# A change to a kernel

A Trainium2 kernel in raw Bass. Each change is traced through the code before it is run; then its result is given, and at the end why.

## The inputs

From the reference program:

~~~python
D_MODEL = 1024
BATCH = 1
SEQ = 512
DEPTH = 2
MEM_LEN = 256
D_FF = 2816
FFN_RES = 0.5
EPS = 1e-6
MIX_W = D_MODEL
CONV_W = D_MODEL // 4
CONV_LEN = 3
HG_HEAD_DIM = 64
HG_W = 3 * D_MODEL // 8
HG_HEADS = HG_W // HG_HEAD_DIM
HG_EXP_CLIP = 80.0
RW_HEAD_DIM = 64
RW_W = MIX_W - CONV_W - HG_W
RW_HEADS = RW_W // RW_HEAD_DIM
RW_DECAY_RANK = 64
RW_A_RANK = 64
RW_G_RANK = 128
RW_PROJ = 3 * RW_W + RW_DECAY_RANK + RW_A_RANK + RW_G_RANK
RW_SPLITS = (RW_W, 2 * RW_W, 3 * RW_W, 3 * RW_W + RW_DECAY_RANK, 3 * RW_W + RW_DECAY_RANK + RW_A_RANK)
RW_DECAY_SCALE = 0.606531
RW_GN_EPS = 64e-5
CONV_PROJ = 3 * CONV_W
HG_PROJ = 4 * HG_W
IN_W = CONV_PROJ + HG_PROJ + RW_PROJ
CHUNK = 64
XA_HEADS = 4
XA_HEAD_DIM = D_MODEL // XA_HEADS
DEPTH_2 = 1
A_HEADS = 4
A_QK_DIM = 64
A_V_DIM = 2 * A_QK_DIM
B_HEADS = 4
B_HEAD_DIM = 64
DILATED_PATTERNS = ((128, 1), (512, 4), (2048, 16))
DILATED_BLK = 128
C_HEADS = 4
C_HEAD_DIM = 64
IDX_HEADS = 8
IDX_DIM = 64
TOPK_MAX = 256
def setup_inputs(seed=0):
    out = dict(first_inputs(seed))
    for name, value in second_inputs(seed + 1).items():
        if name != "x":
            out[name + "_2"] = value
    return out
def setup_inputs(seed=0):
    import zlib
    import numpy as np
    out = dict(_drawn_inputs(seed))
    spreads = {}
    factors = {'conv_b': 3.071,
     'hgrn_lb_logits': 6.726,
     'hgrn_norm': 4.168,
     'rwkv_k_k': 6.96,
     'rwkv_ln_w': 4.694,
     'xattn_norm': 8.0,
     'mem_norm': 7.561,
     'ffn2_norm': 3.686,
     'lam_q1_2': 5.905,
     'lam_k1_2': 5.002,
     'norm_mem_2': 5.256,
     'norm_memkv_2': 3.691,
     'conv_b_2': 11.724,
     'lam_q2_2': 3.824,
     'lam_k2_2': 3.001}
    for name, (base, spread) in spreads.items():
        noise = np.random.default_rng([zlib.crc32(name.encode()), seed]).standard_normal(out[name].shape)
        drawn = base * np.exp(spread * noise) if base else spread * noise
        out[name] = jnp.asarray(drawn.astype(out[name].dtype))
    for name, factor in factors.items():
        out[name] = (out[name] * factor).astype(out[name].dtype)
    return out
~~~

## The kernel

This version passes the check below. Parts that the changes do not touch are left out, as marked.

~~~python
from contextlib import ExitStack, contextmanager
import math
import numpy as np
import concourse.bass as bass
from concourse import mybir
F32 = mybir.dt.float32
F32R = mybir.dt.float32r
I32 = mybir.dt.int32
ALU = mybir.AluOpType
ACT = mybir.ActivationFunctionType
AX = mybir.AxisListType
P = 128
D = 1024
S = 512
L = 2
MEM = 256
DFF = 2816
KD = D // P
KF = DFF // P
C = 64
NCH = S // C
# ... lines 22 to 26 left out
RING = 5
KEPT = 3
# ... lines 29 to 64 left out
    two = lambda m: np.concatenate([m, m], 0).astype(np.float32)
# ... lines 66 to 77 left out
def reach():
# ... lines 79 to 87 left out
    count = (dist <= 128).astype(int) + (dist % 4 == 0) + (dist % 16 == 0)
# ... lines 89 to 91 left out
def stage(nc, *signals):
    with ExitStack() as held:
        sems = [held.enter_context(nc.semaphore(name)) for name in signals]
        with nc.Block(no_gpsimd_drain=True) as block:
            yield (block, *sems)
        first, last = min(s.num for s in sems), max(s.num for s in sems)
        nc.all_engine_barrier(sems_to_clear=range(first, last + 1))
def chain(engine, sem):
    count = [0]
    def link(instruction):
        instruction.then_inc(sem, 1)
        count[0] += 1
        engine.wait_ge(sem, count[0])
# ... lines 105 to 107 left out
class Core:
    def __init__(self, nc, held):
        self.nc = nc
        at = (nc.sbuf_base + 31) // 32 * 32
# ... lines 112 to 116 left out
        self.xa = sb("xa_hi", [P, KD, S], at, F32R), sb("xa_lo", [P, KD, S], at + KD * kb2, F32R)
        self.spare = sb("spare", [P, 2 * KD * S], at)
# ... lines 119 to 126 left out
        self.ring, self.w_hi, self.w_lo = [], [], []
# ... lines 128 to 158 left out
        self.ps = held.enter_context(nc.psum_tensor("ps", [P, 8, 512], F32))
        self.loaded = [held.enter_context(nc.semaphore(f"loaded{j}")) for j in range(RING)]
        self.n_loaded = [0] * RING
# ... lines 162 to 168 stand in the diff
        at = self.layer * NV1 + VEC1[name][0] + k
        return self.vec1[:, at:at + 1]
# ... lines 171 to 174 left out
    def load_block(self, sp, j, block):
        rows, row, width = block
        sp.dma_start(self.ring[j][:, 0:width], rows[row]).then_inc(self.loaded[j], 16)
# ... lines 178 to 181 left out
def rms_norm(core, src, gain, n_tok=S, dst=None, parts=None):
# ... lines 183 to 186 left out
    with stage(nc, "squared", "summed", "rooted", "inverted", "scaled", "upper", "lower") as (
            block, squared, summed, rooted, inverted, scaled, upper, lower):
        @block.scalar
        def _(act):
            for k in range(KD):
                act.activation(sq[:, k * n_tok:(k + 1) * n_tok], src(k), ACT.Square).then_inc(squared, 1)
            act.wait_ge(summed, 1)
            act.activation(root, core.ps[:, 0, 0:n_tok], ACT.Sqrt, bias=core.eps(), scale=1.0 / D).then_inc(rooted, 1)
            if parts:
                for k in range(KD):
                    act.wait_ge(scaled, k + 1)
                    act.activation(parts[0][:, k, :], whole[:, k, :], ACT.Copy).then_inc(upper, 1)
        @block.tensor
        def _(pe):
            for k in range(KD):
                pe.wait_ge(squared, k + 1)
                last = pe.matmul(core.ps[:, 0, 0:n_tok], core.c("ones"), sq[:, k * n_tok:(k + 1) * n_tok],
                                 start=(k == 0), stop=(k == KD - 1))
            last.then_inc(summed, 1)
        @block.vector
        def _(dve):
            dve.wait_ge(rooted, 1)
            dve.reciprocal(root, root).then_inc(inverted, 1)
            dve.wait_ge(inverted, 1)
            for k in range(KD):
                to = whole[:, k, :] if parts else dst(k)
                dve.scalar_tensor_tensor(to, src(k), gain(k), root, ALU.mult, ALU.mult).then_inc(scaled, 1)
            if parts:
                for k in range(KD):
                    dve.wait_ge(upper, k + 1)
                    dve.tensor_tensor(parts[1][:, k, :], whole[:, k, :], parts[0][:, k, :].bitcast(F32),
                                      ALU.subtract).then_inc(lower, 1)
class Stream:
    def __init__(self, core, halved, parted, used):
# ... lines 221 to 226 stand in the diff
            last = {j: max((n for n, at in enumerate(self.slot) if at == j), default=j - RING) for j in range(part.slots)}
            j = min(last, key=last.get)
            self.before.append(last[j])
            self.slot.append(j)
            self.plan.append(block)
        return part
    def sync(self, sp, then=(), aside=None):
        core, total = self.core, len(self.plan)
        self.values += core.ahead
        for n in range(len(core.ahead), total):
            if aside is not None:
# ... lines 238 to 240 left out
            self.values.append(core.load_block(sp, self.slot[n], self.plan[n]))
        core.ahead = []
        for j, block in enumerate(then):
# ... lines 244 to 266 stand in the diff
            if ready is not None:
                ready(k)
            x_hi, x_lo = x(k)
            hi, lo = core.w_hi[j][:, k * P:(k + 1) * P], core.w_lo[j][:, k * P:(k + 1) * P]
# ... lines 271 to 298 left out
        self.core, self.sems = core, dict(zip(names, sems))
        self.stream = Stream(core, self["halved"], self["parted"], self["used"])
# ... lines 301 to 307 left out
class Norm:
    def __init__(self, phase, gain, parts, constants=None):
        self.phase, self.gain, self.parts, self.constants = phase, gain, parts, constants
# ... lines 311 to 314 left out
    def scalar(self, act, k):
        ph, core = self.phase, self.phase.core
# ... lines 317 to 319 left out
        act.activation(self.parts[0][:, k, :], core.resid[:, k, :], ACT.Copy, scale=self.gain(k)).then_inc(ph["upper"], 1)
    def vector(self, dve, k):
        ph, core = self.phase, self.phase.core
# ... lines 323 to 328 left out
        dve.wait_ge(ph["upper"], self.base + k + 1)
        dve.scalar_tensor_tensor(self.parts[1][:, k, :], core.resid[:, k, :], self.gain(k),
                                 self.parts[0][:, k, :].bitcast(F32), ALU.mult, ALU.subtract).then_inc(ph["lower"], 1)
    def tensor_sum(self, pe):
        ph, core = self.phase, self.phase.core
# ... lines 334 to 338 left out
        ph, core = self.phase, self.phase.core
# ... lines 340 to 342 left out
        ph, core = self.phase, self.phase.core
# ... lines 344 to 348 left out
class TwoNorms(Norm):
# ... lines 350 to 353 left out
        self.columns = phase.core.small[:, 104:108]
    def scalar(self, act, k):
        super().scalar(act, k)
        ph, core = self.phase, self.phase.core
# ... lines 358 to 361 left out
        ph, core = self.phase, self.phase.core
# ... lines 363 to 371 left out
        ph, core = self.phase, self.phase.core
# ... lines 373 to 375 left out
        ph, core = self.phase, self.phase.core
# ... lines 377 to 382 left out
        ph, core = self.phase, self.phase.core
# ... lines 384 to 386 left out
        ph, core = self.phase, self.phase.core
        act.wait_ge(ph["step"], 2)
        act.activation(core.total2, core.total2, ACT.Sqrt, bias=core.eps(),
                       scale=1.0 / D).then_inc(ph["rooted2"], 1)
    def scalar_columns(self, act):
        ph = self.phase
        act.wait_ge(ph["lined_up"], 1)
        act.activation(self.columns, ph.core.ps[:, 7, 0:4], ACT.Copy).then_inc(ph["columned"], 1)
    def vector_root(self, dve):
        ph, core = self.phase, self.phase.core
# ... lines 397 to 404 left out
        ph, core = self.phase, self.phase.core
# ... lines 406 to 411 left out
        core = self.phase.core
# ... lines 413 to 431 left out
    def __init__(self, phase, its_blocks, banks, norm=None):
        self.phase, self.core, self.blocks, self.banks, self.norm = phase, phase.core, its_blocks, banks, norm
# ... lines 434 to 462 left out
class Gated(Part):
# ... lines 464 to 471 left out
        ph = self.phase
# ... lines 473 to 481 left out
        ph, p = self.phase, self.base + i // 2
# ... lines 483 to 489 left out
    def rest(self, dve, p):
        ph, k = self.phase, p - self.base
        dve.wait_ge(ph["hid_upper"], p + 1)
        dve.tensor_tensor(self.core.hid_lo[:, k, :], self.prod[:, p % 2, :], self.core.hid_hi[:, k, :].bitcast(F32),
                          ALU.subtract).then_inc(ph["hidden"], 1)
    def vector(self, dve, i):
        ph, core, p = self.phase, self.core, self.base + i // 2
        self.done(dve, i)
        ps = core.ps[:, self.bank(i), :]
# ... lines 499 to 510 left out
class ConvGated(Part):
    def __init__(self, phase, its_blocks, norm, x, first_half):
# ... lines 513 to 519 left out
        spare = self.core.spare
# ... lines 521 to 526 left out
        ph = self.phase
# ... lines 528 to 534 left out
        ph, n = self.phase, self.base + i
# ... lines 536 to 550 left out
    def upper(self, act, p):
        ph = self.phase
        act.wait_ge(ph["whole"], p + 1)
        act.activation(self.core.hid_hi[:, p - self.base // 2, :], self.prod[:, p % 2, :],
                       ACT.Copy).then_inc(ph["hid_upper"], 1)
    def taps(self, dve, i):
        ph, n = self.phase, self.base + i
# ... lines 558 to 567 left out
    def rest(self, dve, p):
        ph, core, k = self.phase, self.core, p - self.base // 2
        dve.wait_ge(ph["hid_upper"], p + 1)
        dve.tensor_tensor(core.hid_lo[:, k, :], self.prod[:, p % 2, :], core.hid_hi[:, k, :].bitcast(F32),
                          ALU.subtract).then_inc(ph["hidden"], 1)
    def vector(self, dve, i):
        ph, core, n = self.phase, self.core, self.base + i
# ... lines 575 to 591 left out
    def __init__(self, phase, its_blocks, k_tiles, x, scale, then=None, banks=(4, 5, 6), source=None, first_banks=None):
# ... lines 593 to 596 left out
        ph = self.phase
# ... lines 598 to 612 left out
        ph, core = self.phase, self.core
# ... lines 614 to 621 left out
class Project(Part):
    def __init__(self, phase, its_blocks, banks, norm, x, dst, n_tok=S, source=None, first_banks=None, root=None, known=None):
        super().__init__(phase, its_blocks, banks, norm)
        self.x, self.dst, self.n_tok, self.source, self.first_banks = x, dst, n_tok, source, first_banks
        self.root, self.known, self.told = phase.core.root[:, :] if root is None else root, known, "projected"
        self.base = phase.take(self.told, self.n)
    def tensor_all(self, pe, aside=None):
        ph, ring = self.phase, len(self.banks)
        for i in range(self.n):
            if i >= ring:
                pe.wait_ge(ph[self.told], self.base + i - ring + 1)
# ... lines 633 to 645 left out
class Values(Part):
    def __init__(self, phase, its_blocks, x, tok_tiles, dst, bank_of, columns, columned, first_banks=None):
        super().__init__(phase, its_blocks, ())
        self.columns, self.columned = columns, columned
        self.x, self.tok_tiles, self.dst, self.bank_of, self.first_banks = x, tok_tiles, dst, bank_of, first_banks
        self.base = phase.take("copied", 2 * tok_tiles)
    def tensor_all(self, pe):
        ph, core = self.phase, self.core
        for n in range(self.n):
            g, b = divmod(n, 4)
# ... lines 656 to 662 stand in the diff
                    x_hi, x_lo = [x[:, 2 * b + k, t * P:(t + 1) * P] for x in self.x]
                    hi, lo = (a[slot][:, k * 512:(k + 1) * 512] for a in (core.w_hi, core.w_lo))
                    pe.matmul(out, x_hi, hi, start=(b + k == 0), stop=False)
# ... lines 666 to 681 left out
class MixIn(Project):
    slots, AHEAD, LORA = 3, 2, 3
    def __init__(self, phase, io, layer, norm, first_banks):
        core = phase.core
# ... lines 686 to 709 left out
        ph, core = self.phase, self.core
# ... lines 711 to 747 left out
    def scalar_aside(self, act, i, link):
        ph, core = self.phase, self.core
# ... lines 750 to 773 left out
        if i >= 18:
# ... lines 775 to 778 left out
            act.activation(self.z[n % 2][:, 1:S + 1], p, ACT.Copy, scale=self.vec("mu", ORDER[i] - RR)).then_inc(
# ... lines 780 to 804 left out
        ph, p = self.phase, self.core.big[:, ORDER[i], :]
# ... lines 806 to 812 left out
        ph, core, p = self.phase, self.core, self.core.big
# ... lines 814 to 843 left out
                dve.tensor_tensor_scan(three(self.b)[:, m], core.c("runs"), three(self.t2)[:, m], 0.0, ALU.mult,
                                       ALU.add).then_inc(ph["cum"], 1)
# ... lines 846 to 881 left out
class Recurrence:
    TURN_V, TURN_K, SCORES, UPDATES, INSIDE, ACROSS = 9, 10, 11, 12, 24, 25
    def __init__(self, phase, mix):
        core = phase.core
        self.phase, self.core, self.mix = phase, core, mix
# ... lines 887 to 893 left out
        self.att, self.kv, self.o = u[8], u[3].rearrange("p (f c) -> p f c", c=NCH), three(u[2])
        self.falls, self.state = u[0], u[7]
    def level(self, i):
        n, late = divmod(i - self.SCORES, 2)
        return (n, late) if 0 <= n <= len(LEVELS) else (None, None)
    def out_at(self, m, h, c):
        at = (4 * m + c // 2) % 8 * C
        return self.core.ps[half(h), 4 + c % 2 + m // 2 * 2, at:at + C]
    def tensor(self, pe, i):
        ph, ps = self.phase, self.core.ps
# ... lines 904 to 916 left out
        n, late = self.level(i)
# ... lines 918 to 944 left out
        if i == self.ACROSS:
            pe.wait_ge(ph["h_inside"], 1)
            state = self.state.rearrange("p (m e c) -> p m e c", m=3, c=NCH)
# ... lines 948 to 955 left out
    def scalar(self, act, i):
        ph, ps = self.phase, self.core.ps
# ... lines 958 to 965 left out
        n, late = self.level(i)
# ... lines 967 to 970 left out
        if i == self.ACROSS + 1:
            for m in range(3):
                act.wait_ge(ph["h_crossed"], 2 if m < 2 else 3)
                dst = self.o[:, m, :].rearrange("p (q r t) -> p r q t", r=2, t=C)
# ... lines 975 to 978 left out
        ph, size = self.phase, LEVELS[n]
# ... lines 980 to 987 left out
        ph = self.phase
# ... lines 989 to 994 left out
        ph, ps = self.phase, self.core.ps
# ... lines 996 to 1005 left out
        for bank in range(4):
# ... lines 1007 to 1010 left out
    def vector(self, dve, i, link):
        ph = self.phase
        n, late = self.level(i)
# ... lines 1014 to 1019 left out
        row = lambda a, m: a[:, m * S:(m + 1) * S]
# ... lines 1021 to 1031 left out
    def blank(self, pool):
        ph = self.phase
# ... lines 1034 to 1039 left out
        core, big = phase.core, phase.core.big
        self.phase, self.core, self.mix = phase, core, mix
# ... lines 1042 to 1053 left out
        ph, core, ps, mix = self.phase, self.core, self.core.ps, self.mix
# ... lines 1055 to 1097 left out
        ph = self.phase
# ... lines 1099 to 1113 left out
        ph, core, ps, mix = self.phase, self.core, self.core.ps, self.mix
# ... lines 1115 to 1148 left out
        ph = self.phase
# ... lines 1150 to 1152 left out
            dve.tensor_tensor_scan(self.m(self.cum, m), self.core.c("runs"), self.m(self.mix.log_w, m), 0.0, ALU.mult,
                                   ALU.add).then_inc(ph["p_cum"], 1)
    def vector(self, dve):
        ph, core, ps, mix = self.phase, self.core, self.core.ps, self.mix
# ... lines 1157 to 1191 left out
class Select:
    WEIGHTS, SCORES, PER_BLOCK = 6, 7, 4
# ... lines 1194 to 1197 left out
        core = phase.core
        self.phase, self.core = phase, core
        self.first, self.n_projected = first, n_projected
# ... lines 1201 to 1207 left out
        ph, d = self.phase, n - self.first
# ... lines 1209 to 1218 left out
        at = (i - self.SCORES) * self.PER_BLOCK
        return range(at, at + self.PER_BLOCK) if 0 <= at < self.n_parts else ()
    def tensor(self, pe, i):
        ph, core, ps = self.phase, self.core, self.core.ps
# ... lines 1223 to 1239 left out
        ph, ps = self.phase, self.core.ps
# ... lines 1241 to 1248 left out
        ph, core, n_rounds = self.phase, self.core, TOPK // 8
# ... lines 1250 to 1321 left out
        self.phase, self.core, self.dram, self.gain = phase, phase.core, dram, gain
# ... lines 1323 to 1326 left out
        self.row, self.columns = self.core.big[:, 18, 0:MEM], self.core.big[:, 18, MEM:MEM + 2]
# ... lines 1328 to 1333 left out
        ph = self.phase
# ... lines 1335 to 1341 left out
        ph, ps = self.phase, self.core.ps
# ... lines 1343 to 1365 left out
class Attend:
    def __init__(self, phase, q, mk, mv, parts, n_projected, n_copied):
        self.phase, self.core, self.q, self.mk, self.mv, self.parts = phase, phase.core, q, mk, mv, parts
# ... lines 1369 to 1379 left out
        ph, ps = self.phase, self.core.ps
# ... lines 1381 to 1392 left out
        ph, ps = self.phase, self.core.ps
# ... lines 1394 to 1401 left out
        ph, ps = self.phase, self.core.ps
# ... lines 1403 to 1439 left out
        ph, ps = self.phase, self.core.ps
# ... lines 1441 to 1453 left out
    def lower(self, dve, h, d):
        ph, n = self.phase, 2 * h + d
        dve.wait_ge(ph["o_upper"], n + 1)
        dve.tensor_tensor(self.parts[1][:, n, :], self.core.ps[:, self.gathered_bank(h, d), :],
                          self.parts[0][:, n, :].bitcast(F32), ALU.subtract).then_inc(ph["o_lower"], 1)
# ... lines 1459 to 1486 left out
    def take_turned(self, act, h, k):
        ph = self.phase
        act.wait_ge(ph["turned"], 2 * h + k + 1)
        act.activation(self.prob_t[:, h % 2, k, :], self.core.ps[:, self.turned_bank(h, k), :],
                       ACT.Copy).then_inc(ph["turned_out"], 1)
    def upper(self, act, h, d):
        ph, n = self.phase, 2 * h + d
        act.wait_ge(ph["gathered_o"], n + 1)
        act.activation(self.parts[0][:, n, :], self.core.ps[:, self.gathered_bank(h, d), :],
                       ACT.Copy).then_inc(ph["o_upper"], 1)
# ... lines 1497 to 1525 left out
class GroupNorm:
    EARLY, LATE = (0, 1, 2, 3, 4), (5, 6, 7)
# ... lines 1528 to 1566 left out
class HeadNorm:
    EARLY, LATE = (4, 5, 6, 7), (0, 1, 2, 3)
# ... lines 1569 to 1608 left out
                                     ALU.mult).then_inc(ph["y_normed"], 1)
class Mixed:
    BEGUN = 4
# ... lines 1612 to 1621 stand in the diff
        st, late = self.phase.stream, self.late
        self.upper(act, late.EARLY[0])
        st.split_hi(act, 0)
        for k in late.EARLY[1:]:
            self.upper(act, k)
        st.split_hi(act, 1)
        late.scalar_squares(act)
# ... lines 1629 to 1637 left out
    def vector_all(self, dve, memory):
        st, late = self.phase.stream, self.late
        self.lower(dve, late.EARLY[0])
        st.split_lo(dve, 0)
        for k in late.EARLY[1:]:
            self.lower(dve, k)
        late.vector_first(dve)
        for n in (1, 2):
            st.split_lo(dve, n)
        late.vector_invert(dve)
        st.split_lo(dve, 3)
        late.vector_last(dve)
# ... lines 1650 to 1656 stand in the diff
        for i in range(self.BEGUN):
            st.some(pe, out.first + i, late.EARLY, out.x, to(i), None if i else ready, closes=False)
            if i == 0:
                late.tensor_sums(pe)
            if i == 1:
                late.tensor_spread(pe)
        for i in range(self.BEGUN):
            st.some(pe, out.first + i, late.LATE, out.x, to(i), None if i else ready,
# ... lines 1665 to 1767 left out
def half(h):
    return slice(C * h, C * h + C)
# ... lines 1770 to 1801 left out
def take_updates(act, ps, kv, taken, base):
    dst = kv.rearrange("p f (b q r) -> p b q r f", b=2, r=2)
    for bank in range(4):
        r, b = divmod(bank, 2)
        act.activation(dst[:, b, :, r, :], ps[:, base + bank, 0:384].rearrange("p (q f) -> p q f", q=2),
                       ACT.Copy).then_inc(taken, 1)
# ... lines 1808 to 1810 left out
    return ps[half(r), 4 * r + 2 * h + n // 8, n % 8 * C:(n % 8 + 1) * C]
def rwkv(core):
# ... lines 1813 to 1819 stand in the diff
    dec = core.small[:, 32:56]
    chunks = lambda x: x.rearrange("p (m c t) -> p m c t", m=3, c=NCH)
# ... lines 1822 to 1831 left out
    with stage(nc, "made", "masked", "made_i", "inverse", "eyed", "blank", "made_x", "took_x",
# ... lines 1833 to 1859 left out
        def _(pe):
# ... lines 1861 to 1868 left out
            for q in range(NCH // 2):
# ... lines 1870 to 1874 left out
                last.then_inc(made, 1)
# ... lines 1876 to 1884 left out
            for n in range(n_merge):
                x, more, here, there = xs[n % 2], n < n_merge - 1, base(n), base(n + 1)
# ... lines 1887 to 1896 left out
                pe.wait_ge(blank, n + 1)
# ... lines 1898 to 1940 left out
        def _(act):
            act.activation(inv.rearrange("p (n t) -> p n t", t=C), core.c("eye").unsqueeze(1).to_broadcast([P, U3 // C, C]),
                           ACT.Copy).then_inc(eyed, 1)
            def clear(n):
                zeros = core.c("eye")[:, 0:1].unsqueeze(1).to_broadcast([P, U3 // 2 // sizes[n], sizes[n]])
                act.activation(columns(xs[n % 2], 1, sizes[n]), zeros, ACT.Copy, scale=0.0).then_inc(blank, 1)
            clear(0)
            clear(1)
            for n in range(n_merge):
                changed = (lambda t: columns(t, 1, sizes[n - 1])) if n else lambda t: t
                for g in range(2):
                    act.wait_ge(made_tt, 2 * n + g + 1)
                    act.activation(changed(turned_of(g)), changed(turned_in(base(n + 1), g)), ACT.Copy).then_inc(took_tt, 1)
                if n + 2 < n_merge:
                    act.wait_ge(made_v, 2 * (n + 1))
                    clear(n + 2)
            act.wait_ge(made_tt, 2 * n_merge + 2)
            act.activation(of_head(final_t, 1), row(base(n_merge) + 2, 0, 12), ACT.Copy).then_inc(took_tt, 1)
        @block.vector
        def _(dve):
# ... lines 1961 to 1967 left out
            for q in range(NCH // 2):
                dve.wait_ge(made, q + 1)
# ... lines 1970 to 1976 left out
            for n, size in enumerate(sizes):
                more, here, there = n < n_merge - 1, base(n), base(n + 1)
# ... lines 1979 to 1986 left out
                if more:
                    for g in range(2):
                        dve.wait_ge(made_v, 2 * n + g + 1)
                        to, more_of = cut(pairs(inv, g), 0, size), cut(two_banks(there, g), 0, size)
# ... lines 1991 to 1994 left out
                else:
                    dve.wait_ge(made_tt, 2 * n_merge + 2)
                    dve.tensor_copy(of_head(final_t, 0), row(there, 0, 12)).then_inc(took_tt, 1)
# ... lines 1998 to 2010 stand in the diff
        solved_of = lambda base, h: ps[:, base + 2 * h:base + 2 * h + 2, 0:384]
        of_head = lambda x, h: x[:, h * U3 // 2:(h + 1) * U3 // 2].rearrange("p (b t) -> p b t", b=2)
# ... lines 2013 to 2015 left out
        out_at = lambda m, h, c: ps[half(h), c % 2 + m // 2 * 2, (4 * m + c // 2) % 8 * C:((4 * m + c // 2) % 8 + 1) * C]
# ... lines 2017 to 2020 left out
        m3 = lambda x: x.rearrange("p (m e) -> p m e", m=3)
# ... lines 2022 to 2029 left out
        def _(pe):
# ... lines 2031 to 2036 left out
            pe.wait_ge(taken_s, 2)
# ... lines 2038 to 2044 left out
            last.then_inc(joined, 1)
            pe.wait_ge(taken_1, 2)
            solve(4, final_t, lambda m, h, c: att_of(q1, m, h, c), solved)
            pe.wait_ge(scaled_w, 4)
            for m, h, c in each():
                last = pe.matmul(out_at(m, h, c), att_of(from_state, m, h, c), att_of(rb, m, h, c), start=True, stop=True)
            last.then_inc(read_out, 1)
            pe.wait_ge(taken_v, 2)
# ... lines 2053 to 2058 left out
            last.then_inc(updated, 1)
            pe.wait_ge(grown_r, 3)
            for m, h, c in each():
                pe.matmul(out_at(m, h, c), token(v_n, m, h, c), att_of(rk, m, h, c), start=(m % 2 == 0 and c < 2),
                          stop=False)
            for m, h, c in each():
# ... lines 2065 to 2099 stand in the diff
                               ps[:, 4 + 2 * r + b, q0 * 192:(q0 + n) * 192].rearrange("p (q f) -> p q f", q=n),
                               ACT.Copy).then_inc(taken_kv, 1)
            act.wait_ge(out_0, 1)
            act.wait_ge(crossed, 1)
            for m in range(2):
# ... lines 2105 to 2110 stand in the diff
            dve.wait_ge(joined, 1)
            to = onto_state.rearrange("p (b q r) f -> p b q r f", b=2, r=2)
            for r, b, q0, n in ((1, 0, 0, 2), (0, 0, 1, 1), (0, 1, 0, 2), (1, 1, 0, 1)):
                before = 4 * b + 2 * q0 + r - 1
                dve.tensor_tensor(
                    to[:, b, q0:q0 + n, r, :].rearrange("p q (m e) -> p q m e", m=3),
                    ps[:, 2 * r + b, q0 * 192:(q0 + n) * 192].rearrange("p (q m e) -> p q m e", q=n, m=3),
                    dv[:, :, before:before + 2 * n - 1:2].rearrange("p m q -> p q m").unsqueeze(3).to_broadcast([P, n, 3, C]),
                    ALU.mult).then_inc(scaled_w, 1)
            dve.wait_ge(read_out, 1)
            for m in range(3):
                to = ar[:, 1, m].rearrange("p (q r) t -> p r q t", r=2)
                dve.tensor_tensor(to, to, tile_out(m), ALU.add).then_inc(grown_r, 1)
            dve.wait_ge(grown_r, 3)
# ... lines 2125 to 2139 stand in the diff
IK_BLOCK = VN
QT = S // P
def block2_attention(core):
# ... lines 2143 to 2160 left out
    with stage(nc, "scored", "topped", "exped", "inverted", "shared", "turned", "turned_out", "gathered",
# ... lines 2162 to 2165 left out
        def _(pe):
            def scores(n):
                h, i = units[n]
                q, k = tiles(h)
                if n >= 2:
                    pe.wait_ge(topped, 2 * (n - 1))
                for w in range(2):
                    pe.matmul(ps[:, 2 * (n % 2) + w, 0:(i + 1) * P], big[half(w), q, i * P:(i + 1) * P],
                              big[half(w), k, 0:(i + 1) * P], start=True, stop=True).then_inc(scored, 1)
            def turn(n):
                h, i = units[n]
                for t in range(n_turns[n], n_turns[n + 1]):
                    pe.wait_ge(shared, t + 1)
                    if t >= 2:
                        pe.wait_ge(turned_out, t - 1)
                    for k in range(i + 1):
                        last = pe.transpose(ps[:, 4 + t % 2, k * P:(k + 1) * P],
                                            probs[:, n % 4, t - n_turns[n], k * P:(k + 1) * P], core.c("ident"))
                    last.then_inc(turned, 1)
            def gather(n):
                h, i = units[n]
                pe.wait_ge(turned_out, n_turns[n + 1])
                if n >= 2:
                    pe.wait_ge(stored, n - 1)
                bank, t = 6 + n % 2, n_turns[n]
                for k in range(i + 1):
                    cols = slice(k * P, (k + 1) * P)
                    if apart[n]:
                        for w in range(2):
                            at = (2 * A_HEADS + h + w - 4) * C
                            last = pe.matmul(ps[half(w), bank, 0:P], v_n[:, k, at:at + C], turned_sb[:, (t + w) % 4, cols],
                                             start=(k == 0), stop=(k == i))
                    else:
                        last = pe.matmul(ps[:, bank, 0:P], v_n[:, k, h * P:(h + 1) * P], turned_sb[:, t % 4, cols],
                                         start=(k == 0), stop=(k == i))
                last.then_inc(gathered, 1)
            for n in range(3):
                scores(n)
            for n in range(len(units)):
                if n + 3 < len(units):
                    scores(n + 3)
                turn(n)
                if n:
                    gather(n - 1)
            gather(len(units) - 1)
        @block.vector
        def _(dve):
# ... lines 2213 to 2256 left out
        def _(act):
            def exps(n):
                h, i = units[n]
                width = (i + 1) * P
                for w in range(2):
                    act.wait_ge(topped, 2 * n + w + 1)
                    s = probs[:, n % 4, w, 0:width]
                    act.activation(s, s, ACT.Exp, scale=-1.0, bias=stats[:, n % 4, w, 0:1],
                                   accum_out=stats[:, n % 4, w, 1:2]).then_inc(exped, 1)
            def store(n):
                h, i = units[n]
                act.wait_ge(gathered, n + 1)
                to = h if h < 4 else 4 + (h - 4) // 2
                act.activation(out[:, to, i * P:(i + 1) * P], ps[:, 6 + n % 2, 0:P], ACT.Copy).then_inc(stored, 1)
            exps(0)
            exps(1)
            for n in range(len(units)):
                if n + 2 < len(units):
                    exps(n + 2)
                h, i = units[n]
                for t in range(n_turns[n], n_turns[n + 1]):
                    act.wait_ge(turned, t + 1)
                    act.activation(turned_sb[:, t % 4, 0:(i + 1) * P], ps[:, 4 + t % 2, 0:(i + 1) * P],
                                   ACT.Copy).then_inc(turned_out, 1)
                if n:
                    store(n - 1)
            store(len(units) - 1)
# ... lines 2284 to 2299 left out
class Setup:
# ... lines 2301 to 2386 left out
    def vector_rest(self, dve):
        ph, core, lam = self.phase, self.core, self.lam
        count = [L + 1]
# ... lines 2390 to 2430 left out
def begin(core, io):
    nc = core.nc
    names = Phase.SIGNALS + Phase.MIXERS + Setup.SIGNALS
    with stage(nc, *names) as (block, *sems):
# ... lines 2435 to 2440 left out
        def _(sp):
            def beside(sp, n):
                if n == RING:
                    setup.sync_rest(sp)
                if n == ffn.parts[1].first + KD:
                    setup.sync_bias(sp)
                mix.sync(sp, n)
            setup.sync(sp)
            phase.stream.sync(sp, blocks(io["mix_out"], 0, KD * P, KEPT), beside)
            sp.wait_ge(core.bias_kept, 16)
            sp.wait_ge(phase["lora"], 32)
            sp.dma_start(core.skewed.rearrange("p (h x) -> p h x", h=HEADS),
                         core.rows.unsqueeze(0).to_broadcast([P, HEADS, REACH])).then_inc(core.bias_kept, 16)
        @block.gpsimd
        def _(pool):
            mix.recurrence.blank(pool)
        @block.tensor
        def _(pe):
            ffn.parts[0].tensor_all(pe, setup.tensor)
            setup.tensor_ready(pe)
            for part in ffn.parts[1:]:
                part.tensor_all(pe)
            mix.tensor_all(pe)
        @block.scalar
        def _(act):
            first_scalar(act)
            act.wait_ge(phase["guarded"], 2)
            ffn.parts[0].scalar_all(act, setup.scalar)
            for part in ffn.parts[1:]:
                part.scalar_all(act)
            mix.scalar_all(act)
        @block.vector
        def _(dve):
            setup.vector_guards(dve)
            first_vector(dve)
            ffn.parts[0].vector_all(dve, setup.vector_steps)
            for part in ffn.parts[1:]:
                part.vector_all(dve)
            mix.vector_all(dve)
def between(core, io, layer):
# ... lines 2481 to 2483 left out
    with stage(nc, *names) as (block, *sems):
# ... lines 2485 to 2494 left out
        if last:
            then = blocks(io["w_out"], 0, KD * P, KEPT)
            n_mixed = phase.given["mixed"]
            order = [*range(IQ, IQ + 4), IK_BLOCK, IK_BLOCK + 1, *range(IQ)]
# ... lines 2499 to 2513 left out
        def _(sp):
            attention.sync(sp)
            phase.stream.sync(sp, then, select.sync if last else mix.sync)
            sp.wait_ge(phase["shifted" if last else "lora"], 16 * (HEADS // 2 if last else 2))
        if not last:
            @block.gpsimd
            def _(pool):
                mix.recurrence.blank(pool)
        @block.tensor
        def _(pe):
            attention.tensor_all(pe)
            ffn2.tensor_all(pe)
            if last:
                w_in.tensor_all(pe)
                values.tensor_all(pe)
            else:
                ffn1.tensor_all(pe)
                mix.tensor_all(pe)
        @block.scalar
        def _(act):
            attention.scalar_all(act)
            ffn2.scalar_all(act)
            if last:
                w_in.scalar_all(act)
                values.scalar_all(act)
            else:
                ffn1.scalar_all(act)
                mix.scalar_all(act)
        @block.vector
        def _(dve):
            attention.vector_all(dve)
            ffn2.vector_all(dve)
            if last:
                w_in.vector_all(dve)
                values.vector_all(dve, lambda dve, n: select.vector(dve, w_in.n + n))
            else:
                ffn1.vector_all(dve)
                mix.vector_all(dve)
def finish(core, io, out):
# ... lines 2553 to 2555 left out
    with stage(nc, *names, "ended", "stored") as (block, *sems, ended, stored):
# ... lines 2557 to 2564 left out
        def _(sp):
            attention.sync(sp)
            phase.stream.sync(sp)
            for k in range(KD):
                sp.wait_ge(ended, k + 1)
                sp.dma_start(out[:, k, :], core.resid[:, k, :]).then_inc(stored, 16)
            sp.wait_ge(stored, 16 * KD)
        @block.tensor
        def _(pe):
            attention.tensor_all(pe)
            ffn.tensor_all(pe)
            last.tensor_sum(pe)
        @block.scalar
        def _(act):
            attention.scalar_all(act)
            ffn.scalar_all(act)
            last.scalar_root(act)
        @block.vector
        def _(dve):
            attention.vector_all(dve)
            ffn.vector_all(dve)
            last.vector_root(dve)
            for k in range(KD):
                h = core.resid[:, k, :]
                dve.scalar_tensor_tensor(h, h, last.gain(k), core.root[:, :], ALU.mult, ALU.mult).then_inc(ended, 1)
# ... lines 2590 to 2654 left out
~~~

## The check

Each version is built for the chip and then run in the instruction-level simulator with its race detector on. The run must end, and the outputs must be finite and agree with the reference within bounds. A version can fail by a data race, a semaphore race, a deadlock, NaN or inf, wrong values, a read of memory that it has not written, or a refusal by the build. The simulator fills memory that was never written with NaN and refuses most reads of bytes that still belong to an earlier tile.

## Change 1, to the kernel above

~~~diff
--- before.py
+++ after.py
@@ -162,7 +162,7 @@
         self.rows = nc.dram_tensor("bias_rows", (HEADS, REACH), F32, kind="Internal").ap()
         self.skewed = nc.dram_tensor("skewed", (P, HEADS * REACH), F32, kind="Internal").ap()
         self.bias_kept = held.enter_context(nc.semaphore("bias_kept"))
-        self.ahead = []
+        self.ahead, self.made = [], 0
     def c(self, name):
         return self.const[:, CONST[name][0]:CONST[name][0] + CONST[name][1]]
     def v1(self, name, k):
@@ -221,6 +221,7 @@
         self.core, self.halved, self.parted, self.used = core, halved, parted, used
         self.plan, self.values = [], []
         self.slot, self.before = [], []
+        self.made, core.made = core.made, 0
     def add(self, part):
         part.first = len(self.plan)
         for block in part.blocks:
@@ -244,23 +245,26 @@
             sp.wait_ge(self.used, max(n for n in range(total) if self.slot[n] == j) + 1)
             core.ahead.append(core.load_block(sp, j, block))
     def split_hi(self, act, n):
-        if n >= len(self.plan):
+        if not self.made <= n < len(self.plan):
             return
         core, j, width = self.core, self.slot[n], self.plan[n][2]
         act.wait_ge(core.loaded[j], self.values[n])
         act.activation(core.w_hi[j][:, 0:width], core.ring[j][:, 0:width], ACT.Copy).then_inc(self.halved, 1)
     def split_lo(self, dve, n):
-        if n >= len(self.plan):
+        if not self.made <= n < len(self.plan):
             return
         core, j, width = self.core, self.slot[n], self.plan[n][2]
-        dve.wait_ge(self.halved, n + 1)
+        dve.wait_ge(self.halved, n + 1 - self.made)
         dve.tensor_tensor(core.w_lo[j][:, 0:width], core.ring[j][:, 0:width], core.w_hi[j][:, 0:width].bitcast(F32),
                           ALU.subtract).then_inc(self.parted, 1)
+    def wait_parted(self, pe, n):
+        if n >= self.made:
+            pe.wait_ge(self.parted, n + 1 - self.made)
     def multiply(self, pe, n, k_tiles, x, out, ready=None, aside=None):
         self.some(pe, n, range(k_tiles), x, out, ready, aside).then_inc(self.used, 1)
     def some(self, pe, n, tiles, x, out, ready=None, aside=None, opens=True, closes=True):
         core, j = self.core, self.slot[n]
-        pe.wait_ge(self.parted, n + 1)
+        self.wait_parted(pe, n)
         for k in tiles:
             if aside is not None:
                 aside(k)
@@ -656,7 +660,7 @@
             if b == 0 and self.first_banks is not None:
                 self.first_banks(pe, g)
             slot = self.phase.stream.slot[self.first + n]
-            pe.wait_ge(ph["parted"], self.first + n + 1)
+            self.phase.stream.wait_parted(pe, self.first + n)
             for t in range(self.tok_tiles):
                 out = core.ps[:, self.bank_of(g, t), :]
                 for k in range(2):
@@ -1612,10 +1616,16 @@
     def __init__(self, phase, late):
         self.phase, self.core, self.late = phase, phase.core, late
         self.order = late.EARLY + late.LATE
+        self.made = len(late.EARLY) if phase.stream.made else 0
+    def count(self, k):
+        return self.order.index(k) + 1 - self.made
     def upper(self, act, k):
-        act.activation(self.core.xa[0][:, k, :], self.core.y[:, k, :], ACT.Copy).then_inc(self.phase["y_upper"], 1)
+        if self.count(k) > 0:
+            act.activation(self.core.xa[0][:, k, :], self.core.y[:, k, :], ACT.Copy).then_inc(self.phase["y_upper"], 1)
     def lower(self, dve, k):
-        dve.wait_ge(self.phase["y_upper"], self.order.index(k) + 1)
+        if self.count(k) <= 0:
+            return
+        dve.wait_ge(self.phase["y_upper"], self.count(k))
         dve.tensor_tensor(self.core.xa[1][:, k, :], self.core.y[:, k, :], self.core.xa[0][:, k, :].bitcast(F32),
                           ALU.subtract).then_inc(self.phase["y_lower"], 1)
     def scalar_all(self, act, memory):
@@ -1650,7 +1660,10 @@
         for k in late.LATE:
             self.lower(dve, k)
     def ready(self, pe):
-        return lambda k: pe.wait_ge(self.phase["y_lower"], self.order.index(k) + 1)
+        def wait(k):
+            if self.count(k) > 0:
+                pe.wait_ge(self.phase["y_lower"], self.count(k))
+        return wait
     def tensor_all(self, pe, out, aside):
         st, late, ready = self.phase.stream, self.late, self.ready(pe)
         to = lambda i: self.core.ps[:, out.bank(i), :]
@@ -1813,7 +1826,6 @@
     nc, ps, big = core.nc, core.ps, core.big
     s = [core.scr[:, n, :] for n in range(9)]
     a = [flat(big[:, 3 * n:3 * n + 3, :]) for n in range(9)]
-    spare = core.spare
     three = lambda x: x.rearrange("p (m t) -> p m t", m=3)
     ar = flat(big[:, 6:12, :]).rearrange("p (w m c t) -> p w m c t", w=2, m=3, c=NCH)
     b_hat, k_hat = a[4], a[5]
@@ -1998,13 +2010,13 @@
                     with_k(2 * n - 1)
     q1, from_v, from_state, onto_state = a[6], a[7], n_t, inv.rearrange("p (c f) -> p c f", c=NCH)
     kv = a[8].rearrange("p (c f) -> p c f", c=NCH)
-    state = spare[:, 0:NCH * 384].rearrange("p (c m f) -> p c m f", c=NCH, m=3)
+    state = a[4].rearrange("p (c m f) -> p c m f", c=NCH, m=3)
     y = a[5]
     head = lambda m, h: slice((2 * m + h) * C, (2 * m + h + 1) * C)
-    with stage(nc, "blank", "started", "first_v", "solved", "joined", "read_out", "updated", "out_0", "taken_s", "taken_1",
+    with stage(nc, "upper", "halved", "parted", "started", "first_v", "solved", "joined", "read_out", "updated", "out_0", "taken_s", "taken_1",
                "taken_v", "scaled_w", "grown_r", "taken_kv", "state_0", "state_1", "step_0", "step_1", "crossed",
                "y_done") as (
-            block, blank, started, first_v, solved, joined, read_out, updated, out_0, taken_s, taken_1, taken_v, scaled_w,
+            block, upper, halved, parted, started, first_v, solved, joined, read_out, updated, out_0, taken_s, taken_1, taken_v, scaled_w,
             grown_r, taken_kv, state_0, state_1, step_0, step_1, crossed, y_done):
         solved_at = lambda base, m, h, c: ps[half(c % 2), base + 2 * h + c // 4,
                                              (c // 2 % 2 * 3 + m) * C:(c // 2 % 2 * 3 + m + 1) * C]
@@ -2065,35 +2077,41 @@
                 last = pe.matmul(out_at(m, h, c), att_of(from_v, m, h, c), att_of(rb, m, h, c), start=False, stop=False)
             last.then_inc(out_0, 1)
             pe.wait_ge(taken_kv, 4)
-            pe.wait_ge(blank, 1)
-            for c in range(1, NCH):
+            for c in range(1, NCH + 1):
                 for h, there, made in ((0, state_0, step_0), (1, state_1, step_1)):
-                    pe.wait_ge(there, c)
+                    if c < NCH:
+                        pe.wait_ge(there, c)
                     if c < NCH - 1:
                         for m in range(3):
                             last = pe.matmul(ps[half(h), 4 + h, m * C:(m + 1) * C], onto_state[half(h), c, m * C:(m + 1) * C],
-                                             state[half(h), c, m, h * C:(h + 1) * C], start=True, stop=True)
+                                             state[half(h), c, m], start=True, stop=True)
                         last.then_inc(made, 1)
                 if c == 1:
                     pe.wait_ge(grown_r, 4)
                 for m in range(3):
-                    at = (4 * m + c // 2) % 8 * C
-                    last = pe.matmul(ps[:, c % 2 + m // 2 * 2, at:at + C], state[:, c, m, :], ar[:, 1, m, c],
-                                     start=False, stop=(m >= 1 and c >= NCH - 2))
+                    for h in range(2):
+                        if 1 <= c - h < NCH:
+                            last = pe.matmul(out_at(m, h, c - h), state[half(h), c - h, m], ar[half(h), 1, m, c - h],
+                                             start=False, stop=(m >= 1 and c - h >= NCH - 2))
             last.then_inc(crossed, 1)
-        @block.gpsimd
-        def _(pool):
-            pool.memset(spare[:, 0:NCH * 384], 0.0).then_inc(blank, 1)
         @block.scalar
         def _(act):
+            def tile_upper(k):
+                act.activation(core.xa[0][:, k, :], core.y[:, k, :], ACT.Copy).then_inc(upper, 1)
+            def block_upper(n):
+                act.wait_ge(core.loaded[n], core.ahead[n])
+                act.activation(core.w_hi[n][:, 0:KD * P], core.ring[n][:, 0:KD * P], ACT.Copy).then_inc(halved, 1)
+            for k in GroupNorm.EARLY:
+                tile_upper(k)
+            block_upper(0)
             for dst, made, taken in ((q1, first_v, taken_1), (from_v, solved, taken_v)):
                 act.wait_ge(made, 1)
                 for h in range(2):
                     act.activation(of_head(dst, h), solved_of(4, h), ACT.Copy).then_inc(taken, 1)
+                block_upper(1 if dst is q1 else 2)
             act.wait_ge(updated, 1)
-            act.wait_ge(blank, 1)
             for h, there in ((0, state_0), (1, state_1)):
-                act.activation(state[half(h), 1, :, h * C:(h + 1) * C], m3(ps[half(h), 4, 0:192]), ACT.Copy).then_inc(there, 1)
+                act.activation(state[half(h), 1], m3(ps[half(h), 4, 0:192]), ACT.Copy).then_inc(there, 1)
             to = kv.rearrange("p (b q r) f -> p b q r f", b=2, r=2)
             for r, b, q0, n in ((1, 0, 0, 2), (0, 0, 1, 1), (0, 1, 0, 2), (1, 1, 0, 1)):
                 act.activation(to[:, b, q0:q0 + n, r, :],
@@ -2105,6 +2123,15 @@
                 act.activation(apart(three(y)[:, m]), tile_out(m), ACT.Copy).then_inc(y_done, 1)
         @block.vector
         def _(dve):
+            def tile_lower(k):
+                dve.wait_ge(upper, GroupNorm.EARLY.index(k) + 1)
+                dve.tensor_tensor(core.xa[1][:, k, :], core.y[:, k, :], core.xa[0][:, k, :].bitcast(F32), ALU.subtract)
+            def block_lower(n):
+                dve.wait_ge(halved, n + 1)
+                dve.tensor_tensor(core.w_lo[n][:, 0:KD * P], core.ring[n][:, 0:KD * P],
+                                  core.w_hi[n][:, 0:KD * P].bitcast(F32), ALU.subtract).then_inc(parted, 1)
+            for k in GroupNorm.EARLY:
+                tile_lower(k)
             dve.wait_ge(started, 1)
             for h in range(2):
                 dve.tensor_copy(of_head(from_state, h), solved_of(0, h)).then_inc(taken_s, 1)
@@ -2125,15 +2152,19 @@
             dve.tensor_tensor(ar[:, 1, :, 1:], ar[:, 1, :, 1:],
                               dv[:, :, 0:NCH - 1].unsqueeze(3).to_broadcast([P, 3, NCH - 1, C]),
                               ALU.mult).then_inc(grown_r, 1)
+            for n in range(KEPT):
+                block_lower(n)
             dve.wait_ge(taken_kv, 4)
             for c in range(1, NCH - 1):
                 for h, there, made in ((0, state_0, step_0), (1, state_1, step_1)):
                     dve.wait_ge(made, c)
-                    dve.tensor_tensor(state[half(h), c + 1, :, h * C:(h + 1) * C], m3(kv[half(h), c, :]),
+                    dve.tensor_tensor(state[half(h), c + 1], m3(kv[half(h), c, :]),
                                       m3(ps[half(h), 4 + h, 0:192]), ALU.add).then_inc(there, 1)
             dve.wait_ge(crossed, 1)
             dve.tensor_copy(apart(three(y)[:, 2]), tile_out(2)).then_inc(y_done, 1)
             dve.wait_ge(y_done, 3)
+            dve.wait_ge(parted, KEPT)
+    core.made = KEPT
 A_HEADS, B_HEADS, C_HEADS, IDX = 4, 4, 4, 8
 HEADS = A_HEADS + B_HEADS + C_HEADS
 AQ, AK, BQ, BK, CQ, CK, IQ, VN, IK = 0, 4, 8, 10, 12, 14, 16, 20, 28
~~~

### Trace

1. Hunks in order.
 - `core.made` starts at 0. `Stream.__init__` takes it and resets it.
 - `split_hi` and `split_lo` skip n < made. The `halved` and `parted` targets drop by made. `wait_parted` replaces the waits in `some` and `Values`.
 - `Mixed` gets `made` (5 or 0) and `count(k)` for `y_upper` and `y_lower`.
 - In `rwkv`, `state` moves from `spare` (stride 384 per chunk, block diagonal) to `a[4]` as (c, m, 64). Semaphore `blank` and the pool memset go. `upper`, `halved` and `parted` come.
 - The PE crossing loop runs c = 1..8, one matmul per head, with head 1 one chunk late.
 - ACT and DVE split `core.y` tiles 0..4 into `core.xa`, and ring blocks 0..2 into `w_hi` and `w_lo`.
 - `core.made = KEPT` at the end.

2. Shape of `state`. `a[4] = flat(big[:, 12:15, :])` has 3*512 = 1536 words, and c*m*f = 8*3*64 = 1536. `state[half(h), c, m]` is [64, 64], `ar[half(h), 1, m, c]` is [64, 64], and the output is `ps[half(h), bank, 64 cols]`. Contraction is over 64 partitions starting at 0 or 64, with output at the same half. The step matmuls already have this form. The old off-diagonal halves were zero, so two 64-row products give the same sums. The zeros are no longer read, so the removed waits on `blank` guard nothing left.

3. Does anyone still need `a[4]` (`b_hat`) when state lands there? The first write is ACT's, after `act.wait_ge(updated, 1)`. PE matmuls complete in order, so all PE reads issued before the `updated` increment are over. PE afterwards reads `v_n`, `rk`, `from_v` (`a[7]`), `rb`, `ar` (`a[2]`, `a[3]`), `onto_state` (`inv`) and `state`. The definitions of `rk` and `rb` are in left-out lines, so their place cannot be read. DVE's printed operands, such as `ar`, `dv`, `onto_state`, `kv` (`a[8]`) and PSUM, are, `state` itself aside, none in `a[4]`. `y = a[5]` is separate. No printed line conflicts.

4. The crossing loop by hand.
 - c=1: waits state_0≥1, step into bank 4 lower half, step_0=1; waits state_1≥1, step into bank 5 upper half. Then grown_r≥4. h=0 chunk 1 goes to banks 1, 1, 3; h=1 would be chunk 0 and is skipped.
 - c=4: h=0 chunk 4 goes to banks 0, 0, 2; h=1 chunk 3 to banks 1, 1, 3. state_1≥4 also covers chunk 3.
 - c=7: no step; waits state≥7. ACT gives 1, and DVE for c=1..6 gives 6, total 7, so the wait is met.
 - c=8: no wait; only h=1 chunk 7, banks 1, 1, 3. `last` is the m=2 matmul and raises `crossed`.
 Every chunk 1..7 is covered once for each head.

5. Can row tiles collide in PSUM? The Trainium skill's PSUM page warns that two TensorE writes from different row tiles into one bank × quadrant collide, and quotes the vendor that different row tiles may not use one bank at the same time. Within an iteration head 0 uses parity c%2 and head 1 uses (c-1)%2, so neighbouring matmuls use different banks. From c to c+1, head 1's last write is bank 2+(c-1)%2. After the steps in banks 4 and 5 (c+1≤6), head 0 opens in bank (c+1)%2, whose last head 1 write lies two matmuls and the steps back. At c+1=7 there are no steps, but the m=2 pair still intervenes and there is a wait on state 7. Halves h=0 and h=1 also lie in different quadrants, so the measured bank × quadrant collision does not arise.

6. Accumulation flags. `start=(m % 2 == 0 and c < 2)` opened banks 0..3 per half earlier; all crossing matmuls have start=False. For each half, bank 0 ends with m=1 chunk 6, bank 1 with m=1 chunk 7, and banks 2 and 3 with m=2 chunks 6 and 7. All of these carry stop. For h=1 the condition uses `c - h`, so it holds at c=7 and c=8.

7. PSUM reuse in the recursion. ACT reads bank 4 for both halves before state_0 and state_1. PE has waited taken_kv≥4, later on ACT's queue than both. PE's step c+1 waits state_h≥c+1, raised by the DVE instruction that read step c. That closes the reuse.

8. New ACT and DVE work in `rwkv`. `tile_upper(k)` gives upper=1..5; `tile_lower` waits 1..5. `dst is q1` is true for the first tuple (same object), so blocks go 0, 1, 2 and halved reaches 3. `block_lower(n)` waits 1, 2, 3. Deadlock? ACT reaches block 2 after `solved`. PE needs taken_1 and whatever precedes `first_v`. Of the DVE products for PE, `taken_s`, `scaled_w` and grown_r to 4 stand before `block_lower`; only `state_0` and `state_1` come after it. PE's `read_out` needs scaled_w≥4, given earlier, not block_lower. No cycle forms.

9. `tile_lower` carries no `then_inc`. Does anything order it before PE's read of `xa[1]`? The reader is in the next stage, behind Block exit and the all-engine barrier. `rms_norm` hands its `lower` writes over the same way, with no waiter. Later DVE `parted` increments, waited by `dve.wait_ge(parted, KEPT)`, also follow it on a strict FIFO queue.

10. Are xa, w_hi and w_lo free? The old memset covered words 0..3071 of `spare`, unordered within the stage, so `xa_hi` tiles 0..4 (words 0..2559) were free. `xa_lo` tiles 0..4 are words 4096..6655, not covered by that evidence. The w_hi and w_lo addresses are left out. Ring blocks 0..2 cannot hold `rwkv` scratch while their loads are in flight. `core.y` tiles 0..4 must already be final, since `Mixed` splits early tiles with no wait at its start; the call order is left out.

11. Loads. `act.wait_ge(core.loaded[n], core.ahead[n])`: `then` enumerates slots j=0, 1, 2 with width KD*P. In the next stream `last` defaults to j-5, so slots 0, 1, 2 are picked in turn. `loaded` lies outside the stage's cleared range. `core.ahead` is untouched by `rwkv`, so `self.values += core.ahead` still has three entries.

12. Next stage, made=3. `split_hi` for 0, 1, 2 returns; n=3 gives halved=1, and `split_lo` waits 3+1-3=1. PE for block 3 waits parted≥1. n=4 gives 2. Could ring reuse count on `parted`? The load guard is left out, yet `split_hi` overwrites w_hi behind `loaded` alone, so loads must follow `used`, which still counts every block.

13. `Mixed` with GroupNorm: order 0..7, made=5. Tile 5 has count 1, tile 7 count 3; tiles 0..4 give ≤0 and are skipped by upper, lower and ready alike. For HeadNorm after `block2_attention`, the last `between` has consumed `core.made` and left 0, so all the old counts return.

14. Weighing. No printed line fails. The riskiest access is `state` over `b_hat`, closed for printed readers by `act.wait_ge(updated, 1)`; next come xa_lo, not covered by the evidence of step 10, and the unseen addresses of w_hi and w_lo. The counts agree on every trip. The forecast is a pass.

Verdict before the run: it passes the check (chance of passing: 80 in 100).

### Result

The version failed with a data race.

~~~text
PsumBankConflict: PSUM bank conflict (core 0): PE WRITE(ps) and the earlier PE WRITE(ps) both use PSUM bank 1, partitions 0-31, and nothing orders them: the earlier instruction is PE instruction #3940 and engine PE is only synchronized with PE instructions through #3861. PSUM collision: two Tensor Engine matmuls from different row tiles (stationary operands at SBUF partitions 64 and 0, tiling mode 64x64) write the same PSUM bank quadrant (partitions 0-63 and 0-63) without ordering. The PE array runs different row tiles of one tiling mode concurrently; on trn2 this is NRT error 1004 (PSUM_COLLISION) at 4 or more fp32 columns per matmul and silently wrong sums at 1-2 columns.
Prior Instruction I-6099 :  PE Matmult out=[dt.float32@ps_set+960:[[4096, 64], [1, 64]]] in=[dt.float32@scr_68_set+891520:[[13824, 64], [1, 64]], dt.float32@big_54_set+961664:[[14848, 64], [1, 64]]] start_tensor_calc=False stop_tensor_calc=False tile_size=(64, 64) tile_position=(64, 0) 
Current Instruction I-6127 :  PE Matmult wait:S[grown_r]>=4 out=[dt.float32@ps_set+512:[[4096, 64], [1, 64]]] in=[dt.float32@big_54_set+4672:[[14848, 64], [1, 64]], dt.float32@big_54_set+6336:[[14848, 64], [1, 64]]] start_tensor_calc=False stop_tensor_calc=False tile_size=(64, 64) tile_position=(0, 0) 
~~~

## Trying a fix

The message sets two PE writes of bank 1, partitions 0-63, against each other. I-6099 writes `ps` word 960, `out_at(1, 0, 7)`; its stationary operand, word 11392 at partition 64, is 640 words into `from_v`. I-6127 writes word 512 for chunk 1, head 0, with `state` word 6336 at partition 0. The product loops pick the row tile by chunk parity, which also picks the bank; the new `state[half(h), c - h, m]` picks it by head, where the old product used all 128 rows. The mirror case is head 1 in even banks. `taken_kv` follows `updated`, likely #3861, not #3940. Queue order does not separate row tiles. A repair can wait for the last `from_v` product, which raises `out_0`; one wait before the first crossing product covers both heads and banks 0 to 3.

~~~diff
--- before.py
+++ after.py
@@ -2088,4 +2088,5 @@
                         last.then_inc(made, 1)
                 if c == 1:
+                    pe.wait_ge(out_0, 1)
                     pe.wait_ge(grown_r, 4)
                 for m in range(3):
~~~

`out_0` is raised once, by the last `from_v` matmul, and matmuls complete in order, so the wait covers #3940 and every earlier product. It cannot deadlock: its increment stands earlier on PE's queue. Within the crossing loop the heads write different quadrants, and the steps in banks 4 and 5 already follow `taken_kv`. No count changes. The remaining risk is a fault later in the run, in the left-out load guards or the carried-over blocks. Chance of passing: 86 in 100.

The patched version passed the check.

The run confirms that waiting on `out_0` orders the product loops before the crossing products, and no later fault showed; the patched version was not run on a chip. The patch cures the fault: it adds a real wait in the PE's stream and leaves the change whole. It gives up any overlap between the tail of the `from_v` loop and the first crossing products. That `taken_kv` reaches back to #3861 is a guess, marked likely; nothing printed numbers that matmul. The definitions of `token` and `att_of` are left out, so that the product loops pick the row tile by chunk parity rests on `solved_at` and on the one address in the message; the wait covers every earlier product either way.

## Why change 1 failed

The deciding rule comes from the message and the Trainium skill's PSUM page: TensorE writes from different row tiles of one tiling mode into one bank and quadrant need an order beyond the queue. The page measured error 1004 at four or more columns; these write 64.

The old crossing matmul contracted all of `state[:, c, m, :]`, so it was no row tile of the 64x64 mode, which protected these banks. Whether the pair would overlap on a chip behind the intervening step matmuls is unclear.

The trace in hindsight. Step 5 asked the right question and compared too little. It checked crossing matmuls only with each other, and there the heads do use different quadrants: head h has both row tile and output at `half(h)`. It never compared the first crossing matmuls with the loop just before, whose increment is `last.then_inc(out_0, 1)`.

The layout was in print: `solved_at` places chunk c at `half(c % 2)`, and ACT copies `from_v` from there with `solved_of(4, h)`. In the failing version no PE wait names `out_0`; the patched version adds one.

Step 5 also leaned on distance ("lies two matmuls and the steps back", "pair still intervenes"), which is no ordering. Step 2 judged the split only by its sums and waits, and missed that the full 128-row contraction had kept row tiles apart. The counts in steps 4, 8, 12 and 13 hold; the forecast of step 14 fell with step 5.

To carry over. When a full-array matmul is split into 64-row tiles, compare each new row tile, bank and quadrant with the writes of the preceding PE loops, not only with its siblings, and look for a PE wait that follows the completion of those earlier matmuls, on a semaphore that they raise or on one that another engine raises after waiting for them.
